# A change to a kernel

A Trainium2 kernel in raw Bass. Each change is traced through the code before it is run; then its result is given, and at the end why.

## The inputs

From the reference program:

~~~python
D_MODEL = 1024
BATCH = 1
SEQ = 512
DEPTH = 4
DEC_BATCH = 8
DEC_SEQ = 8
PAST_LEN = 1024
PAGE_SIZE = 128
N_MIXERS = 3
N_GMLP_LAYERS = (DEPTH + 2) // 3
N_CONV_LAYERS = (DEPTH + 1) // 3
N_MLA_LAYERS = DEPTH // 3
ALPHA = (2.0 * DEPTH) ** 0.25
BETA = (8.0 * DEPTH) ** -0.25
LN_EPS = 1e-5
RMS_EPS = 1e-6
GMLP_DIM = 2 * D_MODEL
GMLP_GROUPS = 8
GMLP_CHUNK = 128
CONV_WIDTH = 31
MLA_HEADS = 8
MLA_Q_RANK = 384
MLA_KV_RANK = 256
MLA_NOPE = 128
MLA_ROPE = 64
MLA_V = 128
ROPE_THETA = 10000.0
Q_BLOCK = 128
MLA_SCALE = (MLA_NOPE + MLA_ROPE) ** -0.5
FFN_DIM = ((8 * D_MODEL + 3 * 256 - 1) // (3 * 256)) * 256
kernel_name = 'hybrid_gmlp_conformer_mla_adaln_deepnorm_step'
~~~

The reference program's inputs, by name, type and shape:

~~~text
x_prompt: float32 [1, 512, 1024]
x_sample: float32 [8, 8, 1024]
cache_ckv: float32 [1, 80, 128, 256]
cache_krope: float32 [1, 80, 128, 64]
state_conv: float32 [1, 8, 30, 1024]
page_table: int32 [8, 8]
c_prompt: float32 [1, 1024]
c_sample: float32 [8, 1024]
ada_w: float32 [4, 1024, 6144]
ada_b: float32 [4, 6144]
ln_mix_g: float32 [4, 1024]
ln_mix_b: float32 [4, 1024]
ln_ffn_g: float32 [4, 1024]
ln_ffn_b: float32 [4, 1024]
ffn_w_gate: float32 [4, 1024, 2816]
ffn_w_up: float32 [4, 1024, 2816]
ffn_w_down: float32 [4, 2816, 1024]
gmlp_w_in: float32 [2, 1024, 4096]
gmlp_ln_g: float32 [2, 2048]
gmlp_ln_b: float32 [2, 2048]
gmlp_w_s: float32 [2, 8, 128, 128]
gmlp_b_s: float32 [2, 8, 128]
gmlp_w_out: float32 [2, 2048, 1024]
conv_w_pw1: float32 [1, 1024, 2048]
conv_b_pw1: float32 [1, 2048]
conv_w_dw: float32 [1, 31, 1024]
conv_b_dw: float32 [1, 1024]
conv_ln_g: float32 [1, 1024]
conv_ln_b: float32 [1, 1024]
conv_w_pw2: float32 [1, 1024, 1024]
conv_b_pw2: float32 [1, 1024]
mla_w_down: float32 [1, 1024, 704]
mla_g_q: float32 [1, 384]
mla_g_kv: float32 [1, 256]
mla_w_uq: float32 [1, 384, 1536]
mla_w_uk: float32 [1, 256, 8, 128]
mla_w_uv: float32 [1, 256, 8, 128]
mla_w_o: float32 [1, 1024, 1024]
~~~

## The kernel

This version passes the check below. Parts that the changes do not touch are left out, as marked.

~~~python
from contextlib import ExitStack
import numpy as np
import concourse.bass as bass
from concourse import mybir
F32 = mybir.dt.float32
F32R = mybir.dt.float32r
I32 = mybir.dt.int32
ACT = mybir.ActivationFunctionType
ALU = mybir.AluOpType
AX = mybir.AxisListType
P = 128
D = 1024
KT = D // P
# ... lines 14 to 28 left out
QT, QC = 4, 32
# ... lines 30 to 84 left out
XW = SEQ + QT * (TG - 1)
# ... lines 86 to 103 left out
def trunk(nc, A, O):
    ctx = ExitStack()
    with ctx:
# ... lines 107 to 303 left out
        const_in = sem("const_in")
# ... lines 305 to 596 left out
                        plan.product(2 if m == 2 else 1, us[1])
                    plan.mark[l, "m", m] = len(plan.srcs)
                    if m == PAIRED_FROM - 1:
                        plan.mark[l, "turned"] = plan.products - 2
                plan.sums_end()
                if n < 2:
                    plan_down_all(wd, first, count)
                    plan.mark[l, "d", n] = len(plan.srcs)
            plan_down_norm(wd, GU[2][0], GU[2][1])
            plan.mark[l, "end"] = len(plan.srcs)
        plan.product(2 * TT)
        for l in range(DEPTH):
            (plan_gmlp, plan_conv, plan_mla)[l % 3](l)
            plan.mark[l, "mix"] = len(plan.srcs)
            plan_ffn(l)
        N_UNITS = len(plan.srcs)
        landed, slot_landed = [], [0] * SLOTS
        for u in range(N_UNITS):
            landed.append(16 * len(plan.srcs[u]) + slot_landed[plan.slot[u]])
            slot_landed[plan.slot[u]] = landed[u]
        block = ctx.enter_context(nc.Block())
        def turns_of(p, by_act):
            return [TURNS * p + i for i in range(TURNS) if (i in ACT_TURNS) == by_act]
        def turn_copied(n):
            by_act = n % TURNS in ACT_TURNS
            done = sum((i % TURNS in ACT_TURNS) == by_act for i in range(n + 1))
            return (turns_act if by_act else turns_dve), done
        def turn_dst(n):
            i = n % TURNS
            if i >= 8:
                return pgrT[:, (i - 8) * 512:(i - 7) * 512]
            return pgT[:, i // 4, i // 2 % 2, i % 2 * 512:(i % 2 + 1) * 512]
        expand_at = []
        turn_at = []
        conv_banks = {}
        ql_at, keys_at = [], []
        stat_banks = {}
        tail_banks = {}
        aux_at = {}
        sum_banks = {}
        def paired_units(l, m):
            return plan.mark[l, "m", m] - 2, plan.mark[l, "m", m] - 1
        def a_before(l):
            return sum((32 if i % 3 == 0 else 16) + 2 * FFN // P * (i < l) for i in range(l + 1))
        def paired_tiles(n):
            first, count = GU[n]
            return range(max(first, PAIRED_FROM), first + count)
        def tail_rows(tt):
            return P if tt < TT - 1 else NS
        def v_order():
            for blk, tt in first_order(2):
                yield blk * 256, 256, tt, blk if tt == TT - 1 else None
            for b in range(V_BLOCKS):
                for ps, tts in enumerate(V_PASSES):
                    for tt in tts:
                        yield 512 + b * VW, VW, tt, 2 + 2 * b + ps if tt == tts[-1] else None
        def first_order(n_blocks):
            for tts in ((0, 1), (2, 3, 4)):
                for blk in range(2):
                    for tt in tts:
                        yield blk, tt
            for blk in range(2, n_blocks):
                for tt in range(TT):
                    yield blk, tt
        ada_b = A["ada_b"].rearrange("l (m c) -> (l m) c", c=P)
        loads = [
            (ident[:], A["c_ident"]),
            (stage[:, 0, :], ada_b[0:P]),
            (stage[0:DEPTH * ADA_M - P, 1, :], ada_b[P:]),
        ]
        for n, name in enumerate(("ln_mix_g", "ln_mix_b", "ln_ffn_g", "ln_ffn_b")):
            loads.append((stage[32 * n:32 * n + 32, 2, :], A[name].rearrange("l (m c) -> (l m) c", c=P)))
        row = 0
        for name in ("conv_b_pw1", "conv_b_dw", "conv_ln_g", "conv_ln_b", "conv_b_pw2", "c_prompt", "c_sample"):
            src = A[name].rearrange("l (m c) -> (l m) c", c=P)
            loads.append((stage[row:row + src.shape[0], 3, :], src))
# ... lines 673 to 679 stand in the diff
                while U.n < end:
                    u = U.n
                    s = plan.slot[u]
                    if plan.free_of(u) is not None:
                        used, count = plan.free_of(u)
                        sp.wait_ge(used, count)
                    at_ = 0
                    for src in plan.srcs[u]:
                        words = src.shape[1] * src.shape[2]
                        sp.dma_start(w_raw[:, s, at_:at_ + words].rearrange("p (k n) -> p k n", k=src.shape[1]), src
                                     ).then_inc(raw_full[s], 16)
                        at_ += words
                    U.up()
            AP = Tally(KT)
            def ada_to(l, end):
                while AP.n < ADA_PAIRS * l + min(ada_ring(l) if l else ADA_PAIRS, end):
                    p = AP.n - ADA_PAIRS * l
                    g, k = divmod(p, KT)
                    if l == 0:
                        buf, full, _, free = ada_place(p)
                        sp.wait_ge(ada_used, free)
                    else:
                        buf, full = ada_slot(l, p), ada_full1[p % ADA1]
                        if p >= ADA1:
                            sp.wait_ge(ada_used, AP.n - ADA1 + 1)
                    sp.dma_start(buf.unsqueeze(1), wcols(A["ada_w"][l], k, k + 1, g * 2048, 2048)).then_inc(full, 16)
                    AP.up()
            def ada_conv_to(l, end):
                while AP.n < ADA_PAIRS * l + end:
                    p = AP.n - ADA_PAIRS * l
                    n = p - ada_ring(l)
                    if n >= 4:
                        sp.wait_ge(ada_used, AP.n - 3)
                    g, k = divmod(p, KT)
                    sp.dma_start(ada_conv[n % 4][:].unsqueeze(1), wcols(A["ada_w"][l], k, k + 1, g * 2048, 2048)
                                 ).then_inc(ada_full_conv[n % 4], 16)
                    AP.up()
            def ffn(l):
                if l + 1 < DEPTH:
                    load_to(plan.mark[l, "mix"])
                    if l == 1:
                        sp.wait_ge(out_done, OUTS * 16)
                    ada_to(l + 1, 3)
                    for n, (first, count) in enumerate(GU):
                        for m in range(first + (first == 0), first + count):
                            load_to(plan.mark[l, "m", m])
                            ada_to(l + 1, ada_asked(l + 1, m))
                        if n < 2:
                            load_to(plan.mark[l, "d", n] - 4)
                            ada_to(l + 1, ada_used_by(l + 1, m) + 2)
                            load_to(plan.mark[l, "d", n] - 2)
                            ada_to(l + 1, ada_used_by(l + 1, m) + ADA1)
                            load_to(plan.mark[l, "d", n])
                    ada_to(l + 1, ADA_PAIRS)
                else:
                    load_to(plan.mark[l, "mix"])
                    for n, name in enumerate(("ln_ffn_g", "ln_ffn_b")):
                        sp.dma_start(fgb[:, n], A[name][l].partition_broadcast(P)).then_inc(fgb_in, 16)
                load_to(plan.mark[l, "end"])
            load_to(1)
            sp.wait_ge(ada_used, 6)
            a_n = Tally()
            for l in range(DEPTH):
                j, t = l // 3, 2 * l
                if l % 3 == 0:
                    for gg in range(2):
                        load_to(plan.mark[l, "v", gg])
                        if l == 0 and gg:
                            ada_to(0, KT + sum(ADA_V[:gg]) + ADA0)
                    for b in range(V_BLOCKS):
                        load_to(plan.mark[l, "v", 2 + b])
                        if l == 0:
                            for q in (2 + 2 * b, 3 + 2 * b):
                                ada_to(0, KT + sum(ADA_V[:q]) + ADA0)
                    sp.wait_ge(h_ready, 4 * t + 4)
                    for ph in range(2):
# ... lines 756 to 794 left out
                            for g, page in enumerate(pages):
                                sp.dma_start(pgs[p % 3][:, b, g, :].unsqueeze(1), A["cache_ckv"][j, bass.ds(page, 1)]
                                             .rearrange("a p c -> p a c")).then_inc(pg_full[p % 3], 16)
                                sp.dma_start(pgrs[p % 3][:, g, b, :].unsqueeze(1), A["cache_krope"][j, bass.ds(page, 1)]
                                             .rearrange("a p c -> p a c")).then_inc(pg_full[p % 3], 16)
                    load_to(plan.mark[l, "q"] + SLOTS)
                    sp.wait_ge(nm_ready, 4 * HEADS + PAIRS)
                    sp.dma_start(uv[:], A["mla_w_uv"][j].rearrange("(c p) h v -> p c (h v)", p=P)
                                 ).then_inc(uv_full, 16)
                    a_n.up(16)
                ffn(l)
                a_n.up(2 * FFN // P)
            def y_rows(tt, cols):
                dst = (O["y_prompt"][0, tt * P:(tt + 1) * P, cols] if tt < TT - 1
                       else O["y_sample"].rearrange("b t d -> (b t) d")[:, cols])
                sp.dma_start(dst, yt[0:tail_rows(tt), tt, cols]).then_inc(y_out, 16)
            for tt in range(2):
                sp.wait_ge(y_pool, tt + 1)
                y_rows(tt, slice(0, D))
            sp.wait_ge(y_dve, 1)
            y_rows(2, slice(512, D))
            sp.wait_ge(y_dve, 2)
            y_rows(3, slice(512, D))
            sp.wait_ge(y_pool, 3)
            y_rows(2, slice(0, 512))
            sp.wait_ge(y_dve, 3)
            y_rows(4, slice(512, D))
            sp.wait_ge(y_dve, 4)
            y_rows(4, slice(0, 512))
            sp.wait_ge(y_pool, 4)
            y_rows(3, slice(0, 512))
            sp.wait_ge(y_out, 16 * 8)
            sp.wait_ge(out_done, OUTS * 16)
            for n in range(2):
                sp.wait_ge(vo_done[n], VOUTS * 16 + 16)
            sp.wait_ge(kv_out, 64)
        @block.gpsimd
        def _(pool):
            def split_to(end):
                while U.n < end:
                    u = U.n
                    s, w = plan.slot[u], plan.words[u]
                    pool.wait_ge(raw_full[s], landed[u])
                    nc.gpsimd.tensor_scalar(w_hi[:, s, 0:w], w_raw[:, s, 0:w], 1.0, 1.0, ALU.mult, ALU.mult
                                            ).then_inc(split_hi, 1)
                    pool.drain()
                    nc.gpsimd.tensor_tensor(w_lo[:, s, 0:w], w_raw[:, s, 0:w], w_hi[:, s, 0:w].bitcast(F32),
                                            ALU.subtract).then_inc(split_lo, 1)
                    U.up()
            U = Tally()
            def diagonals(m):
                for q in range(QT):
                    last = nc.gpsimd.tensor_tensor(
                        diag[:, m % 2, q, 0:PE_TAPS[m]], mask4[:].unsqueeze(1).to_broadcast([P, PE_TAPS[m], QC]),
                        w4[:, q, m, 0:PE_TAPS[m]].unsqueeze(2).to_broadcast([P, PE_TAPS[m], QC]), ALU.mult)
                last.then_inc(diag_ready, 1)
            def conv(l):
                for m in range(KT):
                    split_to(plan.mark[l, min(m + 2, KT - 1)])
                    if m == 0:
                        pool.wait_ge(w4_in, 16 * QT)
                        diagonals(0)
                    pool.wait_ge(full_ready, m + 1)
                    if m >= 2:
                        pool.wait_ge(prod_used, m - 1)
                    win = full_s(full[:, m % 3, :])[:, :, 0:DEC_T]
                    win = bass.AP(tensor=win.tensor, offset=win.offset, ap=[*win.ap, [1, CW]])
                    nc.gpsimd.tensor_tensor(prods[m % 2][:], win, one(wdT, m).unsqueeze(1).unsqueeze(1)
                                            .to_broadcast([P, DEC_B, DEC_T, CW]), ALU.mult).then_inc(prod_ready, 1)
                    if m + 1 < KT:
                        if m:
                            pool.wait_ge(taps_done, m)
                        diagonals(m + 1)
                    if m >= 2:
                        pool.wait_ge(ysq_ready, m - 1)
                        pool.drain()
                        nc.gpsimd.tensor_tensor(s_sum[:], s_sum[:], yc[:, m - 2, :], ALU.add)
                        nc.gpsimd.tensor_tensor(s_sq[:], s_sq[:], sqy[:, m % 2, :], ALU.add).then_inc(q_done, 1)
                    if m == 3:
                        pool.wait_ge(xa_ready, 16 * (2 * l + 1))
                        xs = xa[:, :, SEQ:].rearrange("p m (b t) -> p m b t", b=DEC_B)
                        nc.gpsimd.tensor_tensor(xs, xs, gbw[:, :, 1:NC].unsqueeze(3)
                                                .to_broadcast([P, KT, DEC_B, DEC_T]), ALU.add).then_inc(bias_in, 1)
            FQ = Tally()
            def lower(out, src, hi, done):
                nc.gpsimd.tensor_tensor(out, src, hi.bitcast(F32), ALU.subtract).then_inc(done, 1)
            def forms_early(l, m, q):
                sg_, su = [plan.slot[u] for u in paired_units(l, m)]
                pool.wait_ge(form_sum, 3 * q + 1)
                ug, uu = paired_units(l, m)
                pool.wait_ge(raw_full[sg_], landed[ug])
                nc.gpsimd.tensor_tensor(w_raw[:, su, 0:HALF_UNIT], w_raw[:, sg_, 0:HALF_UNIT],
                                        w_raw[:, su, 0:HALF_UNIT], ALU.subtract)
                pool.drain().then_inc(form_s3, 1)
                pool.wait_ge(form_sum, 3 * q + 2)
                pool.wait_ge(form_hi, 6 * q + 1)
                lower(w_lo[:, sg_, 0:HALF_UNIT], w_raw[:, sg_, 0:HALF_UNIT], w_hi[:, sg_, 0:HALF_UNIT], form_lo_pool)
                pool.wait_ge(form_hi, 6 * q + 5)
                for e in range(2):
                    part_ = slice(e * HALF_UNIT, (e + 1) * HALF_UNIT)
                    lower(w_lo[:, su, part_], w_raw[:, su, part_], w_hi[:, su, part_], form_lo_pool)
            AH = Tally()
            def gated_lower(m):
                for h in (1, 0):
                    pool.wait_ge(gated_hi, AH.up())
                    nc.gpsimd.tensor_tensor(one(a_lo, m, half_cols(h)), pr[:, h, :],
                                            one(a_hi, m, half_cols(h)).bitcast(F32), ALU.subtract
                                            ).then_inc(a_ready, 1)
            def forms_late(l, m, q, ms, first):
                sg_, _ = [plan.slot[u] for u in paired_units(l, m)]
                pool.wait_ge(form_sum, 3 * q + 3)
                lower(w_lo[:, sg_, HALF_UNIT:], w_raw[:, sg_, HALF_UNIT:], w_hi[:, sg_, HALF_UNIT:], form_lo_pool)
                if m != ms[0]:
                    gated_lower(m - 1 - first)
                pool.wait_ge(form_hi, 6 * q + 6)
                lower(s4_lo[:], s4_raw[:], s4_hi[:], form_lo_pool)
            def ffn(l):
                for n in range(len(GU)):
                    ms = paired_tiles(n)
                    split_to(paired_units(l, ms[0])[0])
                    forms_early(l, ms[0], FQ.n)
                    for m in ms:
                        forms_late(l, m, FQ.n, ms, GU[n][0])
                        FQ.up()
                        if m != ms[-1]:
                            forms_early(l, m + 1, FQ.n)
                    U.up(2 * len(ms))
                    split_to(U.n + 2)
                    gated_lower(ms[-1] - GU[n][0])
            for l in range(DEPTH):
                if l % 3 == 1:
                    conv(l)
                elif l % 3 == 2:
                    split_to(plan.mark[l, "q"])
                    for q in range(4):
                        pool.wait_ge(ah_ready, q + 1)
                        hs = slice(2 * q, 2 * q + 2)
                        nc.gpsimd.tensor_tensor(a_lo[:, hs, 0:SEQ], qn[:, hs, 0:SEQ], a_hi[:, hs, 0:SEQ].bitcast(F32),
                                                ALU.subtract).then_inc(a_ready, 2)
                    pool.wait_ge(pg_used, 3)
                ffn(l)
            split_to(N_UNITS)
            pool.wait_ge(fgb_in, 32)
            for n, (tt, cols) in enumerate(((0, slice(0, D)), (1, slice(0, D)), (2, slice(0, 512)), (3, slice(0, 512)))):
                pool.wait_ge(xh_ready, n + 1)
                nc.gpsimd.tensor_tensor(yt[:, tt, cols], yt[:, tt, cols], fgb[:, 0, cols], ALU.mult)
                pool.drain()
                nc.gpsimd.tensor_tensor(yt[:, tt, cols], yt[:, tt, cols], fgb[:, 1, cols], ALU.add
                                        ).then_inc(y_pool, 1)
        @block.tensor
        def _(pe):
            U, G, X, AR, PR, AT, AB = [Tally() for _ in range(7)]
            def take_units(k):
                slots = [plan.slot[U.n + n] for n in range(k)]
                for n, s in enumerate(slots):
                    unit_in[s] = plan.ordinal[U.n + n]
                U.up(k)
# ... lines 952 to 1049 left out
            def transposes(parts):
                b = aux_bank()
                for n, (c0, src) in enumerate(parts):
                    rows, cols = src.shape
                    last = nc.tensor.transpose(pb[0:cols, b, c0:c0 + rows], src, ident[0:rows, 0:rows])
# ... lines 1055 to 1361 left out
            pe.wait_ge(const_in, 16 * N_SETUP)
# ... lines 1363 to 1684 left out
                    pe.wait_ge(turns_dve, (TURNS - len(ACT_TURNS)) * (p + 1))
                    for q in range(3):
                        k0, k1 = (q * 512, (q + 1) * 512) if q < 2 else (TOK - P, TOK)
                        b = BANKS + q
                        for c in range(2):
                            for n in range(2):
                                k = pgT[:, n, c, k0:k1] if q < 2 else ckvT[:, c, k0:k1]
                                mm(pair_rows(b, n, k1 - k0), qas[:, c, 2 * p + n].rearrange("p h t -> p (h t)"), k,
                                   c == 0, False)
                        for n in range(2):
                            rows = slice(ROPE * n, ROPE * (n + 1))
                            k = pgrT[rows, k0:k1] if q < 2 else krT[rows, k0:k1]
                            last = mm(pair_rows(b, n, k1 - k0), qrs[rows, p].rearrange("p h t -> p (h t)"), k,
                                      False, True)
                        last.then_inc(ss_ready, 1)
                def turn_context(p):
                    pe.wait_ge(pg_used, p + 1)
                    for c in range(2):
                        last = nc.tensor.transpose(pb[:, 6, KVR + c * P:KVR + (c + 1) * P], scx[:, c * P:(c + 1) * P],
                                                   ident[:])
                    if p == PAIRS - 1:
                        last.then_inc(ctx_turned, 1)
                turn_pages(0)
                for p in range(PAIRS):
                    sample_scores(p)
                    if p + 1 < PAIRS:
                        turn_pages(p + 1)
                    else:
                        early = take_units(1)
                        half_product(early[0], KT, 0, (a_hi, a_lo), a_waits=AR.n)
                    for q in range(3):
                        pe.wait_ge(sp_ready, 3 * p + q + 1)
                        if q == 2 and p:
                            turn_context(p - 1)
                        for i in range(4 if q < 2 else 1):
                            g = 4 * q + i
                            c0 = i * P if q < 2 else P
                            last = nc.tensor.transpose(pb[:, BANKS + q, c0:c0 + P], sp_[:, g * P:(g + 1) * P], ident[:])
                        last.then_inc(sp_turned, 1)
                    for g in range(PAGES + 1):
                        if g == 0:
                            pe.wait_ge(spt_act, p + 1)
                        elif g % 4 == 0:
                            pe.wait_ge(spt_dve, 2 * p + g // 4)
                        for n in range(2):
                            last = mm(pair_rows(7, n, KVR), spT[:, g, R * n:R * (n + 1)],
                                      pgs[p % 3][:, n, g, :] if g < PAGES else ckv[:, 4, :], g == 0, g == PAGES)
                    last.then_inc(ctx_ready, 1)
                def last_samples(m):
                    if m == 1:
                        turn_context(PAIRS - 1)
                    elif m == 2:
                        pe.wait_ge(uv_full, 32)
                        b = acc_bank()
                        for h in range(HEADS):
                            for c in range(2):
                                if h == 0 and c == 0:
                                    pe.wait_ge(ctxs_done, 1)
                                last = mm(pb[:, b, h * NS:(h + 1) * NS], uv[:, c, h * P:(h + 1) * P], ctxs[:, c, h, :],
                                          c == 0, c == 1)
                        last.then_inc(acc_ready, 1)
                        G.up()
                AR.up(16)
                down_norm(KT, by_half=True, between=last_samples, early=early)
            for l in range(DEPTH):
                (gmlp, conv, mla)[l % 3](l)
                for n, (first, count) in enumerate(GU):
                    gate_up(n, l)
                    AR.up(2 * count)
                    if n < 2:
                        down(count, late=1)
                if l + 1 < DEPTH:
                    down_norm(GU[2][1], late=1)
                else:
                    down_last(GU[2][1])
        @block.scalar
# ... lines 1761 to 1768 stand in the diff
                buf, loaded, _, _ = ada_place(p)
                act.dma_start(buf.unsqueeze(1), wcols(A["ada_w"][0], p, p + 1, 0, 2048)).then_inc(loaded, 16)
            G.up(2 * TT)
            act.wait_ge(coef_ready, 1)
            fn(cact[:, :, 0:NC].rearrange("p k n -> p n k"), par[:, C_C:C_END].rearrange("p (n k) -> p n k", n=NC),
               ACT.Silu).then_inc(act_c, 1)
            act.wait_ge(coef_ready, 2)
            YR, MN = Tally(), Tally()
            def square(m0, m1, h):
                act.wait_ge(y_ready, YR.up())
                fn(sq[:, m0:m1, half_cols(h)], xa[:, m0:m1, half_cols(h)], ACT.Square).then_inc(sq_ready, 1)
            def down_norm():
                square(0, 4, 0)
                square(0, 4, 1)
                square(4, 7, 0)
                square(7, 8, 0)
                G.up(16)
            def deviation(t, h):
                b_mean, b_sq = stat_banks[t, h]
                act.wait_ge(mean_ready, MN.up())
                fn(sqt[:, h, :], pb[:, b_mean, 0:HALF], ACT.Square).then_inc(sq_ready, 1)
                act.wait_ge(var_ready, SV.up())
                fn(pb[:, b_sq, 0:HALF], pb[:, b_sq, 0:HALF], ACT.Sqrt, bias=epsl[:, 0:1]).then_inc(std_ready, 1)
            def apply(t, early, loads=None):
                for h in range(2):
                    if t:
                        deviation(t, h)
                        if h:
                            if t % 2:
                                fn(epsl[:, 4:5], epsl[:, 0:1], ACT.Silu)
                            elif t // 2 % 3 == 1:
                                fn(epsl[:, 4:5], epsl[:, 0:1], ACT.Sigmoid)
                            early()
                    w = HP if h else HALF
                    for g in range(2):
                        n = 4 * t + 2 * h + g
                        if n >= 2:
                            act.wait_ge(h_ready, n - 1)
                        for i in range(4):
                            m = 4 * g + i
                            if m % 2 == 0:
                                act.wait_ge(n_ready, 8 * t + 4 * h + m // 2 + 1)
                            for dst in (hf[:, g, i, 0:w], h_hi[:, m, h * HALF:h * HALF + w]):
                                last = fn(dst, xa[:, m, h * HALF:h * HALF + w], ACT.Identity,
                                          scale=cs[:, t % RING_T, m, 0:1], bias=cb[:, t % RING_T, m, 0:1])
                            if i % 2:
                                last.then_inc(hf_ready, 1)
                    if t and h == 0:
                        square(4, 7, 1)
                        square(7, 8, 1)
                        if loads is not None:
                            loads()
                if t == 0:
                    early()
            def residuals(t, n0=0, n1=2 * KT):
                act.wait_ge(h_ready, 4 * (t + 1))
                for n in range(n0, n1):
                    h, m = divmod(n, KT)
                    fn(xa[:, m, half_cols(h)], xa[:, m, half_cols(h)], ACT.Identity,
                       scale=ag[:, t, m:m + 1], bias=ab[:, t, m:m + 1]).then_inc(xa_ready, 1)
            def final():
                def copy_out(n, tt, q):
                    rows = tail_rows(tt)
                    act.wait_ge(yt_ready, n)
                    fn(yt[0:rows, tt, q * 512:(q + 1) * 512], pb[0:rows, tail_banks[tt, q], :], ACT.Copy
                       ).then_inc(aux_free, 1)
                    act.drain().then_inc(yt_copied, 1)
                def roots(n, t0, t1):
                    act.wait_ge(mv_ready, n)
                    fn(rs[:, t0:t1], mv[:, t0:t1, 1], ACT.Sqrt, bias=epsl[:, 0:1]).then_inc(sd_ready, 1)
                    act.wait_ge(rs_ready, n)
                def standard(out, rows, tt, cols):
                    fn(out, yt[0:rows, tt, cols], ACT.Identity, scale=rs[0:rows, tt:tt + 1],
                       bias=nmr[0:rows, tt:tt + 1]).then_inc(xh_ready, 1)
                for tt in range(TT):
# ... lines 1844 to 1904 left out
            def ffn_gates(n, l):
# ... lines 1906 to 1909 left out
                if n == 0:
# ... lines 1911 to 1917 left out
                    residuals(t, 0, 2)
# ... lines 1919 to 1921 left out
                    residuals(t, 2, 4)
                    first_upper(l, 2, g0)
                    residuals(t, 4, 5)
# ... lines 1925 to 1927 left out
                    residuals(t, 5, 8)
# ... lines 1929 to 1937 left out
                if n == 0:
                    residuals(t, 8, 10)
                    first_upper(l, 5, g0)
                    G.up(8)
                for m in ms:
# ... lines 1943 to 1947 left out
                    if m == PAIRED_FROM:
# ... lines 1949 to 1951 left out
                        residuals(t, 10, 12)
                    if m != ms[0]:
                        gated_upper(m - 1 - first)
                    if n == 0:
                        residuals(t, 12 + 2 * (m - ms[0]), 13 + 2 * (m - ms[0]))
# ... lines 1957 to 1963 left out
                    if n == 0:
                        residuals(t, 13 + 2 * (m - ms[0]), 14 + 2 * (m - ms[0]))
# ... lines 1966 to 1984 left out
            def gmlp(l):
# ... lines 1986 to 1990 left out
                for n, (c0, w, tt, _) in enumerate(v_order()):
# ... lines 1992 to 1998 left out
                    if n == 10:
                        residuals(2 * l)
# ... lines 2001 to 2005 left out
                    if g == 0:
                        act.wait_ge(vr_ready, j + 1)
                    act.wait_ge(vo_done[g % 2], 16 + 16 * (VNA.n + g) // 2 - 8 * (g % 2))
                    if g >= 2:
                        act.wait_ge(a_ready, 8 + KA.n + 4 * (g - 1))
                    for tt in range(TT):
                        last = fn(vn[:, g % 2, tt, :], v_sb[:, tt, g * 256:(g + 1) * 256], ACT.Identity,
                                  scale=vrs[:, tt:tt + 1], bias=vnb[:, tt:tt + 1])
                    last.then_inc(vh_ready, 1)
                normalise_v(0)
                for g in range(GROUPS):
                    for i in (2 * g, 2 * g + 1):
                        for h in range(2):
                            act.wait_ge(acc_ready, G.n + 1)
                            if h == 0:
                                act.wait_ge(acc_free, BANKS + G.n)
                            if i >= 2 and h == 0:
                                act.wait_ge(a_ready, 8 + KA.n + 2 * (i - 1))
                            fn(u_sb[i % 2][:, half_cols(h)], pb[:, G.n % BANKS, 0:HALF], ACT.Gelu
                               ).then_inc(sg_ready, 1)
                            G.up()
                        act.drain().then_inc(acc_free, 2)
                        if i % 2 == 0:
                            act.wait_ge(vn_ready, VNA.n + g + 1)
                            act.dma_start(O["new_gmlp_v_sample"][j].rearrange("b t c -> (b t) c")
                                          [:, g * 256:(g + 1) * 256], vn[NS:P, g % 2, 4, :]).then_inc(vo_done[g % 2], 16)
                    if g + 1 < GROUPS:
                        normalise_v(g + 1)
                    if g == 3:
                        G.up(16)
                VNA.up(GROUPS)
                KA.up(32)
                down_norm()
            def conv_loads():
                st = A["state_conv"][0].rearrange("b r d -> (b r) d")
                for n in range(2):
                    act.dma_start(st_in[:, n, :], st[n * 4 * CTX:(n + 1) * 4 * CTX]).then_inc(st_in_full, 16)
                act.dma_start(wd_in[:], A["conv_w_dw"][0]).then_inc(st_in_full, 16)
                act.dma_start(O["new_conv_sample"][0, :, 0:CTX - DEC_T, :],
                              A["state_conv"][0, :, DEC_T:, :]).then_inc(out_done, 16)
            def conv_first():
                for m in range(2):
                    conv_gate(m, m)
            def conv(l):
                conv_first()
                def spread(m):
                    act.wait_ge(rows_ready, m + 1)
                    if m >= 2:
                        act.wait_ge(taps_done, m - 1)
                    for q in range(QT):
                        src = full[QC * q:QC * (q + 1), m % 3, 0:XW]
                        src = bass.AP(tensor=src.tensor, offset=src.offset, ap=[src.ap[0], [1, QT], [1, XW]])
                        dst = x4[:, m % 2, q]
                        act.dma_start(dst, src).then_inc(x4_full[m % 2], 16)
                def complete(m):
                    fs = full_s(full[:, m % 3, :])
                    if m > 2:
                        act.wait_ge(prod_ready, m - 2)
                    fn(fs[:, :, 0:CTX], one(stT, m).rearrange("p (b r) -> p b r", b=DEC_B), ACT.Copy)
                    fn(fs[:, :, CTX:], bt(snew[:, m % 3, :]), ACT.Copy)
                    act.drain().then_inc(full_ready, 1)
                def output(m):
                    ys, bd = one(yc, m, slice(SEQ, TOK)), one1(par, m, C_DW)
                    act.wait_ge(taps_summed, m + 1)
                    fn(one(yc, m, slice(0, SEQ)), pb[:, conv_banks[m][0], :], ACT.Identity, bias=bd
                       ).then_inc(aux_free, 1)
                    fn(ys, ys, ACT.Identity, bias=bd)
                    act.drain().then_inc(yc_ready, 1)
                def state_rows(m):
                    act.wait_ge(rows_turned, m + 1)
                    for dst, n, c0 in ((st_p, CTX, 0), (st_s, NS, P)):
                        last = fn(dst[:, m * P:(m + 1) * P], pb[0:n, conv_banks[m][1], c0:c0 + P], ACT.Copy)
                    last.then_inc(aux_free, 1)
                spread(0)
                act.wait_ge(wd_ready, 1)
                for q in range(QT):
# ... lines 2082 to 2094 stand in the diff
                        act.wait_ge(yc_ready, m + 1)
                    if m >= 2:
                        act.wait_ge(q_done, m - 1)
                    cols = slice(0, TOK) if m < KT - 1 else half_cols(0)
                    fn(sqy[:, m % 2, cols], yc[:, m, cols], ACT.Square).then_inc(ysq_ready, 1)
                    if m < KT - 1:
                        state_rows(m)
                deviation("conv", 0)
                act.wait_ge(yc_ready, KT + 1)
                fn(sqy[:, (KT - 1) % 2, half_cols(1)], yc[:, KT - 1, half_cols(1)], ACT.Square).then_inc(ysq_ready, 1)
                for h in range(2):
                    if h:
                        act.wait_ge(st_ready, 1)
                        act.dma_start(O["new_conv_prompt"][0, 0], st_p).then_inc(out_done, 16)
                        act.dma_start(O["new_conv_sample"][0, :, CTX - DEC_T:, :], st_s).then_inc(out_done, 16)
                    for m in range(KT):
                        g, i = divmod(m, 4)
                        if h == 0 and m == 4:
                            deviation("conv", 1)
                        if h and i == 0:
                            act.wait_ge(a_ready, KA.n + 8 + 4 * (g + 1))
                        if i % 2 == 0:
                            act.wait_ge(yn_ready, 4 * h + m // 2 + 1)
                        for dst in (hf[:, g, i, :], a_hi[:, m, half_cols(h)]):
                            last = fn(dst, yc[:, m, half_cols(h)], ACT.Silu,
                                      scale=par[:, C_CG + m:C_CG + m + 1], bias=par[:, C_CB + m:C_CB + m + 1])
                        if i % 2:
                            last.then_inc(hfc_ready, 1)
                KA.up(16)
                act.wait_ge(ada_used, ADA_PAIRS * (l + 1))
                down_norm()
            def mla_loads():
                act.dma_start(rtab[:], A["c_rope"]).then_inc(mla_in, 16)
                act.dma_start(gqk[:, 0:QR], A["mla_g_q"][0].partition_broadcast(P)).then_inc(mla_in, 16)
                act.dma_start(gqk[:, QR:], A["mla_g_kv"][0].partition_broadcast(P)).then_inc(mla_in, 16)
                act.dma_start(ukr[:], A["mla_w_uk"][0].rearrange("(c p) h n -> p c (h n)", p=P)
                              ).then_inc(mla_in, 16)
                act.dma_start(pt_sb[:], A["page_table"].rearrange("b g -> (b g)").unsqueeze(0)
                              ).then_inc(pt_in, 16)
            def mla(l):
                residuals(2 * l)
                G.up(11)
                act.wait_ge(out_done, OUTS * 16)
                def square_sums(n, width, c0, tts):
                    for tt in tts:
                        if n or tt == 0:
                            act.wait_ge(d_ready, 2 + tt if n else 1)
                        fn(kn[:, tt, 0:width], dtok[:, tt, c0:c0 + width], ACT.Square, accum_out=ssq[:, tt, n:n + 1])
                    act.drain()
                    part_ = ssq[:, tts[0]:tts[-1] + 1, n]
                    fn(part_, part_, ACT.Sqrt, scale=1.0 / width, bias=epsl[:, 1:2]).then_inc(ssq_ready, 1)
                square_sums(0, QR, 0, range(TT))
                for q in range(4):
                    act.wait_ge(uk_ready, q + 1)
                    fn(ukT[:, 2 * q:2 * q + 2, :].rearrange("p h c -> p (h c)"),
                       pb[:, BANKS + (turn_at[0] + q) % BANKS, :], ACT.Copy).then_inc(aux_free, 1)
                square_sums(1, KVR, QR, range(4))
                def query_upper(k):
                    b_p, b_s = [BANKS + (ql_at[0] + 2 * k + i) % BANKS for i in range(2)]
                    act.wait_ge(ql_turned, 2 * k + 2)
                    fn(ql_hi[:, k, 0:SEQ], pb[:, b_p, :], ACT.Copy)
                    fn(ql_hi[:, k, SEQ:], pb[:, b_s, NS:P], ACT.Copy).then_inc(ql_upper, 1)
                for k in range(2):
                    query_upper(k)
                square_sums(1, KVR, QR, range(4, TT))
                query_upper(2)
                act.wait_ge(kv_ready, 1)
                o_ckv, o_kr = O["new_ckv_prompt"][0, 0], O["new_krope_prompt"][0, 0]
                act.dma_start(o_ckv.rearrange("(t p) c -> p t c", p=P), ckv[:, 0:4, :]).then_inc(kv_out, 16)
                act.dma_start(o_kr.rearrange("(t p) c -> p t c", p=P), kr2[:, 0:4, 0, :]).then_inc(kv_out, 16)
                act.dma_start(O["new_ckv_sample"][0].rearrange("b t c -> (b t) c"), ckv[NS:P, 4, :]
                              ).then_inc(kv_out, 16)
                act.dma_start(O["new_krope_sample"][0].rearrange("b t c -> (b t) c"), kr2[NS:P, 4, 0, :]
                              ).then_inc(kv_out, 16)
                key_banks = [BANKS + (keys_at[0] + i) % BANKS for i in range(BANKS)]
                for k in range(3):
# ... lines 2171 to 2257 left out
        def _(dve):
# ... lines 2259 to 2268 left out
            def split(hi, lo, src):
                v.tensor_copy(hi, src)
                dve.drain()
                return v.tensor_tensor(lo, src, hi.bitcast(F32), ALU.subtract)
# ... lines 2273 to 2314 left out
            def ada_coefs(l, g):
                def add(dst, e):
                    return v.tensor_tensor(
                        dst.rearrange("p (j i) n -> p j i n", j=2),
# ... lines 2319 to 2381 left out
            class Stats:
# ... lines 2383 to 2394 left out
                def normalise(self, m0, m1, src=xa, done=n_ready):
                    x = src[:, m0:m1, half_cols(self.h)]
# ... lines 2397 to 2402 left out
            def samples(t, p):
# ... lines 2404 to 2409 left out
                for src, coef, op in ((x, cs, ALU.mult), (o, cb, ALU.add)):
                    v.tensor_tensor(o, src, coef[:, t % RING_T, ms, 1:NC].unsqueeze(3)
# ... lines 2412 to 2418 left out
            def second_half(p):
                dve.wait_ge(hf_ready, HF.up())
                ms, src = slice(2 * p, 2 * p + 2), hf[:, p // 2, 2 * (p % 2):2 * (p % 2) + 2, :]
                v.tensor_copy(h_hi[:, ms, SEQ:], src[:, :, HP:])
                dve.drain().then_inc(hs_ready, 1)
                v.tensor_tensor(h_lo[:, ms, half_cols(1)], src, h_hi[:, ms, half_cols(1)].bitcast(F32),
# ... lines 2425 to 2725 left out
            def gmlp(l):
# ... lines 2727 to 2768 left out
                def gated_tile(i):
# ... lines 2770 to 2781 left out
                    for cols, src in parts:
                        v.tensor_tensor(src, u_sb[q][:, cols], src, ALU.mult)
                    dve.drain()
                    for cols, src in parts:
                        v.tensor_copy(a_hi[:, m, cols], src)
                    dve.drain()
                    for cols, src in parts:
                        last_ = v.tensor_tensor(a_lo[:, m, cols], src, a_hi[:, m, cols].bitcast(F32), ALU.subtract)
# ... lines 2790 to 2823 left out
            def conv(l):
# ... lines 2825 to 2864 left out
                def state_rows(m, b):
                    for dst, n, c0 in ((st_p, CTX, 0), (st_s, NS, P)):
                        last_ = v.tensor_copy(dst[:, m * P:(m + 1) * P], pb[0:n, b, c0:c0 + P])
# ... lines 2868 to 2933 left out
            def down_tokens(c, tt):
                c0, n = DCH[c]
                dve.wait_ge(acc_ready, G.n + 1)
                if tt == TT - 1:
                    ps, dst = pb[:, G.n % BANKS, 0:n], dtok[:, tt, c0:c0 + n]
                    v.tensor_copy(dst[NS:], ps[0:NS])
                    v.tensor_copy(dst[0:NS], ps[0:NS])
                    dve.drain()
                    v.tensor_tensor(dst[NS:], ps[NS:], dst[NS:], ALU.add).then_inc(acc_free, 1)
# ... lines 2943 to 2948 left out
            def mla(l):
# ... lines 2950 to 2985 left out
                def query_lower(k):
                    dve.wait_ge(ql_upper, k + 1)
                    for cols, src in ((slice(0, SEQ), slice(0, SEQ)), (slice(SEQ, TOK), slice(NS, P))):
                        v.tensor_tensor(ql_lo[:, k, cols], pb[:, aux_of(X.n), src], ql_hi[:, k, cols].bitcast(F32),
# ... lines 2990 to 3222 left out
def kernel(**inputs):
# ... lines 3224 to 3228 left out
    for name, a in arrays.items():
        feeds["in_" + name] = a
        A[name] = nc.dram_tensor("in_" + name, a.shape, mybir.dt.from_np(a.dtype), kind="ExternalInput").ap()
    for name, shape in OUTS_.items():
        O[name] = nc.dram_tensor("out_" + name, shape, F32, kind="ExternalOutput").ap()
# ... lines 3234 to 3236 left out
~~~

## The check

Each version is built for the chip and then run in the instruction-level simulator with its race detector on. The run must end, and the outputs must be finite and agree with the reference within bounds. A version can fail by a data race, a semaphore race, a deadlock, NaN or inf, wrong values, a read of memory that it has not written, or a refusal by the build. The simulator fills memory that was never written with NaN and refuses most reads of bytes that still belong to an earlier tile.

## Change 1, to the kernel above

~~~diff
--- before.py
+++ after.py
@@ -673,7 +673,7 @@
             row += src.shape[0]
         @block.sync
         def _(sp):
-            for dst, src in loads[0::2]:
+            for dst, src in loads:
                 sp.dma_start(dst, src).then_inc(const_in, 16)
             U = Tally()
             def load_to(end):
@@ -1761,8 +1761,6 @@
         def _(act):
             fn = nc.scalar.activation
             G, Q, SV, VNA, KA, LA = Tally(), Tally(), Tally(), Tally(), Tally(), Tally()
-            for dst, src in loads[1::2]:
-                act.dma_start(dst, src).then_inc(const_in, 16)
             act.dma_start(x_in[:, 0:4, :], A["x_prompt"][0].rearrange("(t p) d -> p t d", p=P)).then_inc(x_full, 16)
             act.dma_start(x_in[0:NS, 4, :], A["x_sample"].rearrange("b t d -> (b t) d")).then_inc(x_full, 16)
             for p in range(KT):
@@ -2082,13 +2080,13 @@
                     act.dma_start(w4[:, q], wdq[QC * q:QC * (q + 1)]).then_inc(w4_in, 16)
                 spread(1)
                 act.wait_ge(bias_ready, 1)
-                residuals(2 * l)
                 for m in range(KT):
                     if m < KT - 2:
                         for h in range(2):
                             conv_gate(m + 2, h)
                         spread(m + 2)
                         complete(m + 2)
+                        residuals(2 * l, 2 * KT * m // (KT - 2), 2 * KT * (m + 1) // (KT - 2))
                     if m < KT - 1:
                         output(m)
                     else:
~~~

### Trace

1. Hunk one: `loads[0::2]` becomes `loads` on the sync queue, touching the const_in DMAs into ident and stage. Hunk two: the scalar engine's `loads[1::2]` loop is removed. Hunk three: `residuals(2 * l)` leaves its place before the `for m in range(KT)` loop of the scalar conv, and slices of it run inside the loop for m = 0 to 5, after `complete(m + 2)`. It touches xa, ag, ab and the semaphores h_ready and xa_ready.

2. Hunks one and two together. Is any load lost or doubled? The even and odd slices together equal `loads`, so the const_in total is unchanged. The printed waiter is `pe.wait_ge(const_in, 16 * N_SETUP)`, the full count, which does not depend on which queue issued a DMA. The removed loop held no wait. The scalar queue now begins with the x_in DMAs, which never depended on the loads. This closes on the full-count wait.

3. Slice arithmetic of hunk three, with KT = 8 and KT - 2 = 6. The bounds `16 * m // 6` for m = 0 to 6 are 0, 2, 5, 8, 10, 13, 16. All sixteen pieces run once, so the final xa_ready total is unchanged. After the slices of m = 0, 1, 2, 3, 4, 5 the pieces done are 2, 5, 8, 10, 13, 16.

4. Baseline of xa_ready. Each full `residuals(t)` gives 16 increments. Layer 0 does `residuals(2 * l)` in gmlp at n == 10, and its ffn gates do pieces 0 to 16 of the next t, so conv (l = 1, the only l below 4 with l % 3 == 1) starts from 32. After all sixteen pieces it is 48.

5. The h_ready wait in each slice is `act.wait_ge(h_ready, 4 * (t + 1))` = 12 for t = 2, now repeated. Once met it stays met in the same queue, and the first slice meets it at m = 0, before any xa write. No new order problem on that side.

6. Who waits for xa_ready during conv? In the printed lines, GpSimd, in its own conv loop at m == 3: `pool.wait_ge(xa_ready, 16 * (2 * l + 1))`, that is 48. Before the edit, all sixteen pieces preceded the scalar loop. Now 48 needs the slice of scalar trip m = 5. Does the scalar engine need GpSimd progress beyond its m = 3 before then?

7. GpSimd counts. In trip m it increments prod_ready to m + 1, then for m >= 2 increments q_done to m - 1, and then at m = 3 reaches the xa_ready wait. So before that wait prod_ready = 4 and q_done = 2. Trip m = 4 would give prod_ready = 5 and q_done = 3, but it comes later on the same queue.

8. Scalar trips by hand. Trip 0: complete(2) has no prod_ready wait (m > 2 is false); slice 0 to 2. Trip 1: complete(3) waits `prod_ready, 1`. Trip 2: complete(4) waits 2; after its slice 8 pieces are done; then `act.wait_ge(q_done, m - 1)` asks 1, given by GpSimd trip 2. Trip 3: complete(5) waits 3, 10 pieces done, q_done 2, given by GpSimd trip 3 ahead of its xa_ready wait. Trip 4: complete(6) waits prod_ready 4, given in GpSimd trip 3; the slice, once reached, would bring pieces to 13, so xa_ready to 45.

9. Still in scalar trip 4, before the Square into `sqy[:, m % 2, cols]`, stands `if m >= 2: act.wait_ge(q_done, m - 1)`, asking 3. That comes from GpSimd trip 4, behind the wait for xa_ready 48 with at most 45 available. The last three increments are the slice 13 to 16 of scalar trip 5, behind this very wait. The cycle is closed.

10. Could anything else supply the increments? The printed xa_ready increments are in `residuals` alone; part of the vector code is left out. But 48 equals exactly the scalar total through this layer's conv, and it guards the GpSimd add on all xa sample columns, so it means the sixteen pieces. Likewise q_done comes from the GpSimd statistics adds. Even past the q_done wait, complete(7) in trip 5 would ask prod_ready 5 before its slice, and that too comes from GpSimd trip 4.

11. Other places: operands of the slices are the same activations with the same ag and ab, so there is no build question. The cycle is a fixed consequence of counts, independent of timing, and no printed line gives an earlier race. The forecast is a hang: scalar on q_done 3, GpSimd on xa_ready 48, in layer 1's conv.

Verdict before the run: it deadlocks (chance of passing: 3 in 100).

### Result

The version deadlocked.

~~~text
DeadlockException: Deadlock detected!
simulate(): machine quiescent with 43 timeline(s) still parked — deadlock:
  core 0 I-12126: parked on SemWait { wait: SyncWait { sync_type: semaphore, id: 127, ant_name: Some("split_hi"), wait_mode: sem_ge_imm, wait_value: Some(93), wait_reg: None }, receive_overhead_ns: 29 }
  core 0 I-1214
~~~

## Trying a fix

Step 9 found a cycle: q_done 3 against xa_ready 48. The message's one legible wait, I-12126 on split_hi at 93, fits it: only `split_to` on the stopped GpSimd queue raises split_hi in the printed code. The next entry is cut at I-1214.

~~~diff
--- before.py
+++ after.py
@@ -2087,5 +2087,6 @@
                         spread(m + 2)
                         complete(m + 2)
-                        residuals(2 * l, 2 * KT * m // (KT - 2), 2 * KT * (m + 1) // (KT - 2))
+                        if m < 4:
+                            residuals(2 * l, 4 * m, 4 * m + 4)
                     if m < KT - 1:
                         output(m)
~~~

Four slices of four bring xa_ready to 48 in scalar trip 3. The strongest GpSimd counts asked by then are prod_ready 3 and q_done 1, both given before its wait for 48. `spread(5)` asks taps_done 4, whose diagonals(3) come from GpSimd trip 2. The sixteen pieces stay spread through the loop. The remaining risk is a left-out vector or tensor wait that relied on residuals finishing before the loop, which looks unlikely. Chance of passing: 86 in 100.

The patched version passed the check.

The pass confirms that completing the sixteen pieces in scalar trip 3 removes the deadlock; the patched version was not run on a chip. It cures the fault and leaves GpSimd's wait for 48 as it was. It gives up part of the spreading, since scalar trips 4 and 5 now carry no piece. Hunks one and two were never run alone, so the pass does not prove them separately.

## Why change 1 failed

The deciding rule comes from the code: an increment queued behind a wait cannot help to meet that wait, and here in-order queues each held what another asked for. Before the change, all sixteen pieces stood ahead of the scalar loop, so none of them lay behind a wait on GpSimd's progress in that loop. A chip would hang too, since its semaphore waits are the same.

The trace in hindsight. The forecast of a hang was right. Steps 8 and 9 decided it: at most 13 pieces ahead of the q_done wait of scalar trip 4, and a third q_done that GpSimd trip 4 alone would give. Step 10's side remark also recounts: complete(7) asks prod_ready 5, which GpSimd trip 4 would give. In scalar trip 4 `output(4)` waits for taps_summed 5 ahead of the q_done wait, and no step counts it. Its increments are in left-out code, and the legible part of the message shows neither wait, so the scalar queue may have stopped there first. The q_done wait closes the cycle either way. Steps 4 and 10 rested partly on left-out code for the xa_ready total; the deadlock fits that total, and so does the pass of the patched version, which leaves the wait for 48 alone and moves only the pieces. No second fault showed.

To carry over. When work that signals a semaphore is spread over the trips of a loop on one engine, find the trip that completes the count another engine waits for, and check that no earlier wait in the first engine's loop needs, directly or through a third engine, something that the other engine issues after its own wait.
